# A change to a kernel

A Trainium2 kernel in Tile. Each change is traced through the code before it is run; then its result is given, and at the end why.

## The inputs

From the reference program:

~~~python
D_MODEL = 1024
BATCH = 1
SEQ = 256
DEPTH = 2
N_MIXERS = 2
N_NSA_LAYERS = (DEPTH + 1) // 2
N_DIFF_LAYERS = DEPTH // 2
HEAD_DIM = 64
ROPE_DIM = HEAD_DIM // 4
ROPE_THETA = 500000.0
NSA_HEADS = D_MODEL // HEAD_DIM
NSA_GROUPS = 4
NSA_HPG = NSA_HEADS // NSA_GROUPS
CMP_BLOCK = 32
CMP_STRIDE = 16
CMP_HIDDEN = 2 * HEAD_DIM
SEL_BLOCK = 64
SEL_TOPK = 16
WINDOW = 512
NSA_Q_CHUNK = 64
NSA_Q_W = NSA_HEADS * HEAD_DIM
NSA_KV_W = NSA_GROUPS * HEAD_DIM
NSA_IN = NSA_Q_W + 6 * NSA_KV_W + 3 * NSA_HEADS
DIFF_HEADS = D_MODEL // (2 * HEAD_DIM)
DIFF_V_DIM = 2 * HEAD_DIM
DIFF_W = DIFF_HEADS * 2 * HEAD_DIM
DIFF_IN = 3 * DIFF_W
ATT_BLOCK = 128
D_FF = 4 * D_MODEL
EPS = 1e-6
NEG_INF = -1e30
SEL_FORCE = 1e6
kernel_name = "hybrid_nsa_diffattn_adaln_trunk"
~~~

The reference program's inputs, by name, type and shape:

~~~text
x: float32 [1, 256, 1024]
c: float32 [1, 1024]
positions: int32 [1, 256]
ln_mix_g: float32 [2, 1024]
ln_mlp_g: float32 [2, 1024]
w_ada: float32 [2, 1024, 6144]
b_ada: float32 [2, 6144]
w_mlp_in: float32 [2, 1024, 4096]
w_mlp_out: float32 [2, 4096, 1024]
nsa_w_in: float32 [1, 1024, 2608]
nsa_b_gate: float32 [1, 48]
nsa_q_gain: float32 [1, 64]
nsa_k_gain: float32 [1, 3, 64]
nsa_pe_k: float32 [1, 32, 64]
nsa_w_ck1: float32 [1, 2048, 128]
nsa_w_ck2: float32 [1, 128, 64]
nsa_pe_v: float32 [1, 32, 64]
nsa_w_cv1: float32 [1, 2048, 128]
nsa_w_cv2: float32 [1, 128, 64]
nsa_w_out: float32 [1, 1024, 1024]
diff_w_in: float32 [1, 1024, 3072]
diff_q_gain: float32 [1, 64]
diff_k_gain: float32 [1, 64]
diff_lq1: float32 [1, 64]
diff_lk1: float32 [1, 64]
diff_lq2: float32 [1, 64]
diff_lk2: float32 [1, 64]
diff_subln_g: float32 [1, 128]
diff_w_out: float32 [1, 1024, 1024]
~~~

## The kernel

This version passes the check below. Parts that the changes do not touch are left out, as marked.

~~~python
import math
from contextlib import ExitStack
import concourse.bass as bass
import concourse.tile as tile
from concourse import mybir
from concourse._compat import with_exitstack
F32 = mybir.dt.float32
F32R = mybir.dt.float32r
I32 = mybir.dt.int32
AF = mybir.ActivationFunctionType
ALU = mybir.AluOpType
AX = mybir.AxisListType
PSUM = bass.MemoryType.PSUM
P = 128
D = 1024
KT = D // P
S = 256
DFF = 4096
EPS = 1e-6
NEG = -1e30
LAM_INIT = 0.8 - 0.6 * math.exp(-0.3 * 1)
RND = 12582912.0
INV2PI = 0.15915494309189535
PI2 = (6.28125, 0.0019350051879882812, 3.0199157663446334e-07)
HALF_PI = 1.5707963267948966
@with_exitstack
def body(ctx: ExitStack, tc: tile.TileContext, a):
    nc = tc.nc
    vec, act, pool, pe = nc.vector, nc.scalar, nc.gpsimd, nc.tensor
    cp = ctx.enter_context(tc.tile_pool(name="cp", bufs=1))
    wp = ctx.enter_context(tc.tile_pool(name="wp", bufs=1))
    tp = ctx.enter_context(tc.tile_pool(name="tp", bufs=1))
    ap_ = ctx.enter_context(tc.tile_pool(name="ap", bufs=1))
    sp = ctx.enter_context(tc.tile_pool(name="sp", bufs=1))
    pp = ctx.enter_context(tc.tile_pool(name="pp", bufs=1, space=PSUM))
    def bank(tag="tr"):
        return pp.tile([P, 512], F32, name=tag, tag=tag, bufs={"acc": 4, "sc": 2, "tr": 2}[tag])
    def tmp():
        return tp.tile([P, 512], F32, name="t", tag="t", bufs=8)
    def w4(name, dt=F32):
        return wp.tile([P, 1024], dt, name=name, tag="w", bufs=31)
    def q4():
        return w4("q4").rearrange("p (i s) -> p i s", i=4)
    def z4():
        return w4("z4", F32R).rearrange("p (i s) -> p i s", i=4)
    def small(shape, name, bufs=3, dt=F32):
        return sp.tile(shape, dt, name=name, tag=name, bufs=bufs)
    def split(h, l, src):
        act.copy(h, src)
        vec.tensor_tensor(l, src, h.bitcast(F32), op=ALU.subtract)
    def mm3(out, x, w, start, stop):
        pe.matmul(out, x[0], w[0], start=start, stop=False, skip_group_check=True)
        pe.matmul(out, x[0], w[1], start=False, stop=False, skip_group_check=True)
        pe.matmul(out, x[1], w[0], start=False, stop=stop, skip_group_check=True)
    look, ahead_dma = [3], [16]
    items, units = [], []
    pos = {"dma": 0, "unit": 0}
    def k2(r):
        return r.rearrange("p (k n) -> p k n", k=2)
    def k4(r):
        return r.rearrange("p (k n) -> p k n", k=4)
    def whole(r):
        return r
    def plan(*srcs, n=1024):
        items.append(srcs)
        units.append(("w", len(items) - 1, n))
        return len(units) - 1
    def plan_ada(l, c0, fin):
        st = {}
        for k in range(KT):
            items.append([(whole, a["w_ada"][l, k * P : (k + 1) * P, c0 : c0 + 1024])])
            units.append(("a", len(items) - 1, st, k, fin))
    def plan_ada_pe(src, fin):
        for j in range(4):
            items.append(src(j))
        units.append(("p", len(items) - 4, fin))
    def plan_first(j):
        def src(i):
            w = a["w_ada"][0, 256 * i : 256 * i + 256].rearrange("(k p) n -> p k n", p=P)
            return [((lambda r, e=e: k2(r)[:, :, 256 * e : 256 * e + 256]), w[:, :, c0 : c0 + 256])
                    for e, c0 in enumerate((256 * j, D + 256 * j))]
        def fin(acc):
            cs = ada_cols_pe(acc)
            set_shift(0, 0, 2 * j, cs[:, 0:2])
            set_scale(0, 0, 2 * j, cs[:, 2:4])
        plan_ada_pe(src, fin)
    done = {}
    raws = {}
    def issue(n):
        while pos["dma"] < min(len(items), n):
            i = pos["dma"]
            pos["dma"] += 1
            raws[i] = w4("wr")
            for f, src in items[i]:
                nc.sync.dma_start(f(raws[i]), src)
# ... lines 96 to 133 left out
    def done_to(u, hold=None):
        while pos["unit"] <= u:
            do_unit(hold)
    def use(u):
        ahead = 0
        for v in range(u, len(units)):
            if units[v][0] == "w":
                ahead += 1
                if ahead > look[0] - 1:
                    break
            done_to(v)
        h, l = done.pop(u)
        return lambda c, w: (h[:, c : c + w], l[:, c : c + w])
    def weave(side, fill):
        for n in side:
            for _ in range(n or 0):
                next(fill, None)
        for _ in fill:
            pass
    def chain(*gens):
        for g in gens:
            yield from g
    ident = cp.tile([P, P], F32, name="ident")
    consts = cp.tile([P, 384 + 8 + 34 + 8], F32, name="consts")
# ... lines 158 to 162 left out
    NR = 44
# ... lines 164 to 167 left out
    xt = cp.tile([P, 2, D], F32, name="xt")
# ... lines 169 to 182 left out
    nhalf = cp.tile([P, 1], F32, name="nhalf")
    vec.memset(nhalf, -0.5)
    onesP = cp.tile([P, P], F32, name="onesP")
    vec.memset(onesP, 1.0)
    vec.memset(rows, 0.0)
    condz = cp.tile([P, 8, 32], F32, name="condz")
# ... lines 189 to 191 left out
    def rsqrt_mean(ss, w, shape, name):
        m, r, t = (small(shape, name + c) for c in "mrt")
        vec.tensor_scalar(m, ss, 1.0 / w, EPS, op0=ALU.mult, op1=ALU.add)
        act.activation(t, m, AF.Ln)
        act.activation(r, t, AF.Exp, scale=-0.5)
        vec.tensor_tensor(t, r, r, op=ALU.mult)
        vec.tensor_tensor(t, t, m, op=ALU.mult)
        vec.tensor_scalar(t, t, -0.5, 1.5, op0=ALU.mult, op1=ALU.add)
        vec.tensor_tensor(r, r, t, op=ALU.mult)
        return r
# ... lines 202 to 205 left out
    cex = small([P, 8], "cex", 1)
    act.activation(cex, ccol, AF.Exp, scale=-1.0)
    vec.tensor_scalar(cex, cex, 1.0, None, op0=ALU.add)
    vec.reciprocal(cex, cex)
    cond = cp.tile([P, 8], F32, name="cond")
    vec.tensor_tensor(cond, ccol, cex, op=ALU.mult)
    vec.tensor_copy(condz[:, :, 0], cond)
    modA, modB = {}, {}
    for l in range(2):
        for m in range(2):
            modA[l, m] = cp.tile([P, 8], F32, name=f"mA{l}{m}")
            modB[l, m] = cp.tile([P, 8], F32, name=f"mB{l}{m}")
    gates_row = {}
    def ada_cols_pe(acc):
        bk = bank()
        for b in range(4):
            pe.transpose(bk[:, b * P : (b + 1) * P], acc[:, b * P : (b + 1) * P], ident)
        cs = small([P, 8], "acs", 2)[:, 0:4]
        vec.reduce_sum(cs, bk.rearrange("p (b r s) -> p b r s", b=4, s=32)[:, :, :, 0], axis=AX.X)
        return cs
    def ada_cols(acc):
        bk = bank()
        for c in range(4):
            pe.matmul(bk[32 * c : 32 * c + 32, 0:256], onesP[:, 0:32], acc[:, 256 * c : 256 * c + 256], start=True,
                      stop=True, skip_group_check=True, tile_position=(0, 32 * c))
        row = tmp()[:, 0:256]
        act.copy(row, bk[:, 0:256])
        bk = bank()
# ... lines 234 to 239 left out
    def set_shift(l, m, k0, cs):
        n = cs.shape[1]
        b0 = 48 * l + 24 * m + k0
        vec.tensor_tensor(modB[l, m][:, k0 : k0 + n], cs, bcol[:, b0 : b0 + n], op=ALU.add)
    def set_scale(l, m, k0, cs):
        n = cs.shape[1]
        b0 = 48 * l + 24 * m + 8 + k0
        c0 = 96 + 16 * m + 8 * l + k0
        A = modA[l, m][:, k0 : k0 + n]
        vec.tensor_tensor(A, cs, bcol[:, b0 : b0 + n], op=ALU.add)
        vec.scalar_tensor_tensor(A, A, 1.0, bcol[:, c0 : c0 + n], op0=ALU.add, op1=ALU.mult)
    def fin_shift(l, m):
        return lambda acc: set_shift(l, m, 0, ada_cols(acc))
    def fin_scale(l, m):
        return lambda acc: set_scale(l, m, 0, ada_cols(acc))
    def gate_bias(l, m):
        g = cp.tile([P, D], F32, name="g", tag="g", bufs=1)
        c0 = (2 + 3 * m) * D
        nc.gpsimd.dma_start(g, a["b_ada"][l : l + 1, c0 : c0 + D].to_broadcast([P, D]))
        return g
    def gate_half(g, n, acc):
        bk = bank()
        pe.matmul(bk, onesP, acc, start=True, stop=True)
        ns = slice(n * 512, (n + 1) * 512)
        vec.tensor_tensor(g[:, ns], bk, g[:, ns], op=ALU.add)
    def fin_gate(l, m):
        def f(acc):
            g = gate_bias(l, m)
            for n in range(2):
                gate_half(g, n, acc[:, n * 512 : (n + 1) * 512])
            gates_row[l, m] = g
        return f
    def plan_part_pe(l, m, j):
        g = {}
        def src(n):
            c0 = (3 * m + j) * D + 512 * n
            return lambda i: [(k2, a["w_ada"][l, 256 * i : 256 * i + 256, c0 : c0 + 512]
                               .rearrange("(k p) n -> p k n", p=P))]
        def fin(n):
            def f(acc):
                if j < 2:
                    (set_shift, set_scale)[j](l, m, 4 * n, ada_cols_pe(acc))
                    return
                if n == 0:
                    g[0] = gate_bias(l, m)
                gate_half(g[0], n, acc)
                gates_row[l, m] = g[0]
            return f
        return [lambda n=n: plan_ada_pe(src(n), fin(n)) for n in range(2)]
    def plan_part(l, m, j):
        fin = (fin_shift(l, m), fin_scale(l, m), fin_gate(l, m))[j]
        plan_ada(l, (3 * m + j) * D, fin)
    w_in = a["nsa_w_in"].rearrange("o (k p) n -> p (o k) n", p=P)
    w_dif = a["diff_w_in"].rearrange("o (k p) n -> p (o k) n", p=P)
    w_no = a["nsa_w_out"].rearrange("o (f h i d) n -> (o f) h d i n", f=2, h=2, i=4)
    w_do = a["diff_w_out"].rearrange("o (f i p) n -> p (o f) i n", f=2, i=4)
    def plan_rows(src3, c0, parts=((), (), (), ())):
        us = []
        for i in range(4):
            us.append(plan((k2, src3[:, 2 * i : 2 * i + 2, c0 : c0 + 512])))
            for q in parts[i]:
                q()
        return us
    def plan_nsa_out(f, n):
        return [plan(*[((lambda r, h=h: k2(r[64 * h : 64 * h + 64])), w_no[f, h, :, 2 * e : 2 * e + 2, n * 512 : (n + 1) * 512])
                       for h in range(2)]) for e in range(2)]
    def plan_diff_out(f, n):
        return [plan((k2, w_do[:, f, 2 * e : 2 * e + 2, n * 512 : (n + 1) * 512])) for e in range(2)]
    U = {}
    for k in range(KT):
        if k == 0:
            plan_first(0)
            U["first", 0] = len(units) - 1
        U["kv", k] = [plan((lambda r, n=n: r[:, 0:n], w_in[:, k, c0 : c0 + n]), n=n)
                      for c0, n in ((1024, 1024), (2048, 560))]
        if k in (1, 3, 5):
            plan_first((k + 1) // 2)
            U["first", (k + 1) // 2] = len(units) - 1
    U["q", 0] = plan_rows(w_in, 0)
    g1, h2, c2 = (plan_part_pe(0, m, j) for m, j in ((0, 2), (1, 0), (1, 1)))
    U["q", 1] = plan_rows(w_in, 512, ((), g1[0:1], (), g1[1:2]))
    U["o", 0] = plan_nsa_out(0, 0)
    h2[0]()
    h2[1]()
    U["o", 0] += plan_nsa_out(0, 1)
    c2[0]()
    c2[1]()
    U["o", 1] = plan_nsa_out(1, 0) + plan_nsa_out(1, 1)
    def plan_mlp(l, extra):
        w1 = a["w_mlp_in"][l].rearrange("(k p) n -> p k n", p=P)
        w2 = a["w_mlp_out"][l].rearrange("(f p) n -> p f n", p=P)
        NB = DFF // 512
        def up(b):
            for f2 in range(2):
                c0 = b * 512 + f2 * 256
                U["up", l, b, f2] = [plan((k4, w1[:, 4 * e : 4 * e + 4, c0 : c0 + 256])) for e in range(2)]
        def down(b):
            for n in range(2):
                U["dn", l, b, n] = [plan((k2, w2[:, 4 * b + 2 * e : 4 * b + 2 * e + 2, n * 512 : (n + 1) * 512]))
                                    for e in range(2)]
        up(0)
        for b in range(1, NB):
            up(b)
            if extra and b > 1:
                plan_part(*extra.pop(0))
            down(b - 1)
        down(NB - 1)
    plan_mlp(0, [(0, 1, 2), (1, 0, 0), (1, 0, 1), (1, 1, 0)])
    g1, c2 = (plan_part_pe(1, m, j) for m, j in ((0, 2), (1, 1)))
    fills = {1: g1, 2: c2}
    for j, nm in enumerate(("k", "q", "v", "k", "q", "v")):
        c0 = {"q": 0, "k": 1024, "v": 2048}[nm] + 512 * (j // 3)
        U["d" + nm, j // 3] = plan_rows(w_dif, c0, ((), fills[j][0:1], (), fills[j][1:2]) if j in fills else [()] * 4)
    for f in range(2):
        U["do", f] = plan_diff_out(f, 0) + plan_diff_out(f, 1)
    plan_mlp(1, [(1, 1, 2)])
    def sum_sq(t, n, ss):
        act.activation(tmp(), xt[:, t, n * 512 : (n + 1) * 512], AF.Square, accum_out=ss[:, 0, n : n + 1])
        if n == 0:
            vec.tensor_scalar(ss[:, 1, 0:1], ss[:, 0, 0:1], 1.0 / D, EPS, op0=ALU.mult, op1=ALU.add)
        else:
            vec.scalar_tensor_tensor(ss[:, 1, 1:2], ss[:, 0, 1:2], 1.0 / D, ss[:, 1, 0:1], op0=ALU.mult, op1=ALU.add)
    pows = []
    def norm_rows(t, ss):
        r = small([P, 1], "lnr")
        pows.append(pool.tensor_tensor(r, ss[:, 1, 1:2], nhalf, op=ALU.pow))
        xh = [tmp(), tmp()]
        vec.tensor_scalar(xh[0], xt[:, t, 0:512], r, None, op0=ALU.mult)
        act.mul(xh[1], xt[:, t, 512:1024], r)
        return xh
    bcol = cp.tile([P, P], F32, name="bcol")
    hh = ap_.tile([P, KT, S], F32R, name="hh", tag="hh")
    hl = ap_.tile([P, KT, S], F32R, name="hl", tag="hl")
    hf4 = [w4("hf").rearrange("p (k s) -> p k s", k=4) for _ in range(2)]
    issue(8)
    sss = [small([P, 2, 2], "lnss") for _ in range(2)]
    for t in range(2):
        for n in range(2):
            sum_sq(t, n, sss[t])
# ... lines 379 to 406 left out
    gbg = cp.tile([P, 128], F32, name="gbg")
    for c0, src in ((0, a["nsa_q_gain"][:, 0:16]), (16, a["nsa_k_gain"][0, 1:2, 0:16]), (32, a["nsa_k_gain"][0, 2:3, 0:16]),
                    (48, a["diff_q_gain"][:, 0:16]), (64, a["diff_k_gain"][:, 0:16]), (80, a["nsa_b_gate"])):
        n = src.shape[1]
        nc.gpsimd.dma_start(gbg[:, c0 : c0 + n], src.to_broadcast([P, n]))
    for j, n in enumerate(("diff_lq1", "diff_lq2", "diff_lk1", "diff_lk2")):
        nc.gpsimd.dma_start(rows[40 + j : 41 + j, 0:64], a[n])
    b_kc, b_vc, b_ks = bank("acc"), bank("acc"), bank("acc")
    b_m = [bank("acc"), bank("sc")]
    b_v = [bank("sc"), bank("tr")]
    def modulate(k):
        hk = hf4[k // 4][:, k % 4]
        i = act.activation(hk, hk, AF.Identity, scale=modA[0, 0][:, k : k + 1], bias=modB[0, 0][:, k : k + 1])
        split(hh[:, k], hl[:, k], hk)
        return i
    def kv_products(k):
        wu = [done.pop(u) for u in U["kv", k]]
        def w_(c, n):
            return tuple(z[:, c % 1024 : c % 1024 + n] for z in wu[c // 1024])
        st, sp_ = k == 0, k == KT - 1
        x_ = hh[:, k], hl[:, k]
        for bk, c0 in ((b_kc, 0), (b_vc, 256)):
            for m in range(2):
                mm3(bk[:, m * S : (m + 1) * S], w_(c0 + m * P, P), x_, st and m == 0, sp_)
        yield
        for t in range(2):
            ts = slice(t * P, (t + 1) * P)
            x_ = hh[:, k, ts], hl[:, k, ts]
            mm3(b_ks[:, t * 256 : t * 256 + 256], x_, w_(512, 256), st and t == 0, sp_)
            mm3(b_m[t][:, 0:256], x_, w_(768, 256), st, sp_)
            mm3(b_m[t][:, 256:512], x_, w_(1024, 256), False, sp_)
            mm3(b_v[t][:, 0:304], x_, w_(1280, 304), st, sp_)
        yield
    def rotary():
        ang = small([P, 2, 8], "ang", 1)
# ... lines 442 to 444 left out
        vec.tensor_scalar(kk, ang, INV2PI, RND, op0=ALU.mult, op1=ALU.add)
        vec.tensor_scalar(kk, kk, RND, None, op0=ALU.subtract)
# ... lines 447 to 450 left out
        vec.tensor_tensor(aab, aab, ang, op=ALU.max)
        vec.tensor_scalar(aab, aab, -1.0, HALF_PI, op0=ALU.mult, op1=ALU.add)
        trig = cp.tile([P, 2, 2, 8], F32, name="trig")
# ... lines 454 to 457 left out
    def tables():
        cols = cp.tile([P, NR], F32, name="cols")
# ... lines 460 to 468 left out
        grot = cp.tile([P, 5], F32, name="grot")
        vec.tensor_copy(grot[:, 0:1], cols[:, 33:34])
        vec.tensor_copy(grot[:, 1:5], cols[:, 35:39])
        vec.memset(grot[0:16, :], 1.0)
        vec.memset(grot[64:80, :], 1.0)
        csg = cp.tile([P, 5, 2, 2, 2, 8], F32, name="csg")
        for j in range(5):
            vec.tensor_tensor(csg[:, j].rearrange("p c t r f -> p (c t) r f"),
                              trig.rearrange("p c t f -> p (c t) f")[:, :, None, :].to_broadcast([P, 4, 2, 8]),
                              gr[:, j].rearrange("p (r f) -> p r f", r=2)[:, None].to_broadcast([P, 4, 2, 8]), op=ALU.mult)
        return cols, bg, pe2, gq_full, gk0, subg, grot, csg
    held = []
    done_to(U["first", 0], held)
    done_to(U["kv", 0][0], held)
    while held:
# ... lines 484 to 487 left out
    for k in range(KT):
        g = kv_products(k)
        if k % 2 == 0:
# ... lines 491 to 493 left out
            if k == 4:
                cols, bg, pe2, gq_full, gk0, subg, grot, csg = tables()
            next(g)
            next(g)
            if k < 6:
                done_to(U["first", k // 2 + 1], held)
        elif k < 7:
            next(g)
            held.pop()()
            next(g)
            modulate(k + 1)
            done_to(U["kv", k + 1][-1])
            modulate(k + 2)
        else:
            done_to(U["q", 0][1])
            next(g)
            next(g)
    startup.close()
    ctx.enter_context(tc.issue_after(ld_i.ins))
    def rope(q, j, t, nh):
        q2 = q[:, :, 0:16].rearrange("p h (r f) -> p h r f", r=2)
        A = small([P, 8, 2, 8], "ropeA", 1)[:, 0:nh]
        B = small([P, 8, 2, 8], "ropeB", 1)[:, 0:nh]
        for o, cs in ((A, 0), (B, 1)):
            vec.tensor_tensor(o, q2, csg[:, j, cs, t][:, None, :, :].to_broadcast([P, nh, 2, 8]), op=ALU.mult)
        vec.tensor_tensor(q[:, :, 0:8], A[:, :, 0], B[:, :, 1], op=ALU.subtract)
        vec.tensor_tensor(q[:, :, 8:16], A[:, :, 1], B[:, :, 0], op=ALU.add)
    def head_norms(blocks, j, nh, finish, perm=False, plain=None, fill=1):
        n = nh * 64
        rs, qs = [], []
        for b in blocks:
            sq = tmp()[:, 0:n]
            act.activation(sq, b, AF.Square)
            ss = small([P, 8], "hns")[:, 0:nh]
            vec.reduce_sum(ss, sq.rearrange("p (h d) -> p h d", d=64), axis=AX.X)
            rs.append(rsqrt_mean(ss, 64, [P, nh], f"hn{nh}"))
        yield fill
        for b, r in zip(blocks, rs):
            q = small([P, 512], "qn", 2)[:, 0:n]
            qh, src = (z.rearrange("p (h d) -> p h d", d=64) for z in (q, b))
            if perm:
                for h in range(2):
                    vec.tensor_tensor(qh.rearrange("p (i h) d -> p h i d", h=2)[:, h], src[:, 4 * h : 4 * h + 4],
                                      r[:, 4 * h : 4 * h + 4, None].to_broadcast([P, 4, 64]), op=ALU.mult)
            else:
                vec.tensor_tensor(qh, src, r[:, :, None].to_broadcast([P, nh, 64]), op=ALU.mult)
            qs.append(q)
        yield fill
        if plain is not None:
            for t, q in enumerate(qs):
                bk = bank()
                for i in range(n // P):
                    pe.transpose(bk[:, i * P : (i + 1) * P], q[:, i * P : (i + 1) * P], ident)
                plain(t, bk)
        for t, q in enumerate(qs):
            rope(q.rearrange("p (h d) -> p h d", d=64), j, t, nh)
        yield fill
        for t, q in enumerate(qs):
            bk = bank()
            for i in range(n // P):
                pe.transpose(bk[:, i * P : (i + 1) * P], q[:, i * P : (i + 1) * P], ident)
            finish(t, bk)
    def new_kz():
        k = w4("kz").rearrange("p (g h s) -> p g h s", g=2, h=2)
        for h in range(2):
            pool.memset(k[64 * (1 - h) : 64 * (1 - h) + 64, :, h], 0.0)
        return k
    def to_kz(j, kzs):
        def f(t, bk):
            for i, k in enumerate(kzs):
                for h in range(2):
                    ps_ = slice(64 * h, 64 * h + 64)
                    vec.tensor_scalar(k[ps_, :, h, t * P : (t + 1) * P],
                                      bk[ps_, 2 * i * P : (2 * i + 2) * P].rearrange("p (g s) -> p g s", g=2),
                                      grot[ps_, j : j + 1], None, op0=ALU.mult)
        return f
    def to_q4(dst, gain):
        def f(t, bk):
            act.activation(dst[:, :, t * P : (t + 1) * P], bk.rearrange("p (i s) -> p i s", i=4), AF.Copy, scale=gain)
        return f
    def proj_first(us):
        bks = [bank("acc") for _ in range(2)]
        ws = [use(u) for u in us]
        for t in range(2):
            ts = slice(t * P, (t + 1) * P)
            for k in range(KT):
                mm3(bks[t], (hh[:, k, ts], hl[:, k, ts]), ws[k // 2](k % 2 * 512, 512), k == 0, k == KT - 1)
        return bks
    def proj_rows(us):
        bks = [bank("acc") for _ in range(2)]
        def steps():
            for e, u in enumerate(us):
                w = use(u)
                for k2 in range(2):
                    k = 2 * e + k2
                    for t in range(2):
                        ts = slice(t * P, (t + 1) * P)
                        mm3(bks[t], (hh[:, k, ts], hl[:, k, ts]), w(k2 * 512, 512), k == 0, k == KT - 1)
                yield
        return bks, steps()
    kz = [new_kz() for _ in range(2)]
    vt = [w4("vt") for _ in range(2)]
    vcp = [v[:, 512:1024].rearrange("p (g i d) -> p g i d", g=2, i=4) for v in vt]
    gates = cp.tile([P, 2, 16, 3], F32, name="gates")
    gcmp = cp.tile([P, 2, 16], F32, name="gcmp")
    kcbd = cp.tile([P, 2, 2, 16], F32, name="kcbd")
    pool.memset(kcbd, 0.0)
    kc2 = []
    for bk in (b_kc, b_vc):
        c2 = tmp().rearrange("p (g j) -> p g j", g=4)
        for gp in range(2):
            for h in range(2):
                for par in range(2):
                    src = bk[64 * h : 64 * h + 64, gp * S : gp * S + S].rearrange("p (j r) -> p r j", r=2)[:, par]
                    (act.copy if par else vec.tensor_copy)(c2[64 * par : 64 * par + 64, 2 * gp + h], src)
        kc2.append(c2)
    for br in range(2):
        for t in range(2):
            vps = b_m[t][:, 0:256] if br == 0 else b_v[t][:, 0:256]
            act.copy(vt[t][:, 256 * br : 256 * br + 256], vps)
    def kv_post():
        yield from head_norms([b_ks[:, 0:256], b_ks[:, 256:512]], 1, 4, to_kz(1, kz[0:1]))
        yield from head_norms([b_m[0][:, 256:512], b_m[1][:, 256:512]], 2, 4, to_kz(2, kz[1:2]))
        for t in range(2):
            gz = small([P, 48], "gz", 2)
            vec.tensor_tensor(gz, b_v[t][:, 256:304], bg, op=ALU.add)
            act.activation(gz, gz, AF.Exp, scale=-1.0)
            vec.tensor_scalar(gz, gz, 1.0, None, op0=ALU.add)
            vec.reciprocal(gates[:, t].rearrange("p h j -> p (h j)"), gz)
            vec.tensor_scalar(gcmp[:, t], gates[:, t, :, 0], rowm[:, t : t + 1], None, op0=ALU.mult)
        yield 0
    def compress():
        hb = bank()
        for kv in range(2):
            z = w4("z").rearrange("p (m g c) -> p m g c", m=16, g=4)
            pool.memset(z[:, :, :, 15], 0.0)
            for mh in range(2):
                for g in range(4):
                    vec.tensor_tensor(z[:, 8 * mh : 8 * mh + 8, g, 0:15],
                                      kc2[kv][:, g, 8 * mh : 8 * mh + 120].rearrange("p (c m) -> p m c", m=8),
                                      pe2[kv][:, 8 * mh : 8 * mh + 8][:, :, None].to_broadcast([P, 8, 15]), op=ALU.add)
            zs.append(z)
            yield 0
        for m in range(16):
            for kv in range(2):
                pe.matmul(hb[64 * kv : 64 * kv + 64, 0:P], zs[kv][:, m].rearrange("p g c -> p (g c)"),
                          w1c[2 * kv + m // 8][:, m % 8], start=m == 0, stop=m == 15, skip_group_check=True)
        he = small([P, P], "he", 1)
        act.activation(he, hb[:, 0:P], AF.Exp, scale=-1.0)
        vec.tensor_scalar(he, he, 1.0, None, op0=ALU.add)
        vec.reciprocal(he, he)
        vec.tensor_tensor(he, hb[:, 0:P], he, op=ALU.mult)
        yield 1
        tb = bank()
        pe.transpose(tb[:, 0:P], he, ident)
# ... lines 649 to 651 left out
        vec.tensor_copy(hidv, tb[:, 64:P].rearrange("p (q c) -> p q c", q=2)[:, :, None, :].to_broadcast([P, 2, 4, 32]))
        yield 1
        kb = bank()
        for h in range(2):
            pe.matmul(kb[64 * h : 64 * h + 64, 0:32], w2c[0], hid.rearrange("p (gp h) c -> p h gp c", h=2)[:, h],
                      start=True, stop=True, skip_group_check=True)
        sq = small([P, 32], "csq", 1)
        act.activation(sq, kb[:, 0:32], AF.Square)
        for gp in range(2):
            vb = bank()
            pe.matmul(vb[:, 0:64], hidv[:, gp].rearrange("p i c -> p (i c)"), w2c[1], start=True, stop=True)
            vec.tensor_tensor(vt[gp][:, 512:1024].rearrange("p (e d) -> p e d", e=8),
                              vb[:, 0:64][:, None, :].to_broadcast([P, 8, 64]),
                              own[:, :, None].to_broadcast([P, 8, 64]), op=ALU.mult)
        yield 1
        sb = bank()
        pe.matmul(sb[:, 0:32], bdones, sq, start=True, stop=True)
        rr = rsqrt_mean(sb[:, 0:32], 64, [P, 32], "cr")
        for h in range(2):
            ps_ = slice(64 * h, 64 * h + 64)
            vec.scalar_tensor_tensor(kcbd[ps_, :, h, :], kb[ps_, 0:32].rearrange("p (g c) -> p g c", g=2),
                                     gk0[ps_], rr[ps_].rearrange("p (g c) -> p g c", g=2), op0=ALU.mult, op1=ALU.mult)
        yield 0
    zs = []
    w1c, w2c = [], []
# ... lines 677 to 685 left out
    def cmp_branch(hf, qC):
        bk = bank()
        for i in range(4):
            pe.matmul(bk[32 * i : 32 * i + 32, 0:256], kcbd[:, hf].rearrange("p h c -> p (h c)"), qC[:, i], start=True,
                      stop=True, skip_group_check=True, tile_position=(0, 32 * i))
        sT = tmp()[:, 0:256]
        act.copy(sT, bk[:, 0:256])
        bk = bank()
        for t in range(2):
            pe.transpose(bk[:, t * P : (t + 1) * P], sT[:, t * P : (t + 1) * P], ident)
        sc = tmp()[:, 0:256].rearrange("p (t e c) -> p t e c", t=2, e=8)
        bv = bk[:, 0:256].rearrange("p (t e c) -> p t e c", t=2, e=8)
        mx = small([P, 2, 8], "cmx", 2)
        for t in range(2):
            vec.tensor_tensor(sc[:, t], bv[:, t], mcmp[:, t][:, None, :].to_broadcast([P, 8, 16]), op=ALU.add)
        vec.reduce_max(mx, sc, axis=AX.X)
        vec.tensor_tensor(sc, sc, mx[:, :, :, None].to_broadcast([P, 2, 8, 16]), op=ALU.subtract)
        act.activation(sc, sc, AF.Exp, scale=0.125)
        sm = small([P, 2, 8], "csm", 2)
        vec.reduce_sum(sm, sc, axis=AX.X)
        vec.reciprocal(sm, sm)
        gv = gcmp[:, :, 8 * hf : 8 * hf + 8].rearrange("p t (h i) -> p t i h", h=2)
        smv = sm.rearrange("p t (i h) -> p t i h", h=2)
        for t in range(2):
            vec.tensor_tensor(smv[:, t], smv[:, t], gv[:, t], op=ALU.mult)
        vec.tensor_tensor(sc, sc, sm[:, :, :, None].to_broadcast([P, 2, 8, 16]), op=ALU.mult)
        yield 1 - hf
        bk = bank()
        for t in range(2):
            pe.transpose(bk[:, t * P : (t + 1) * P], sc[:, t].rearrange("p e c -> p (e c)"), ident)
        pc = small([P, S], "pcT", 2)
        act.copy(pc, bk[:, 0:256])
        pcs[hf] = pc
    pcs = {}
    T2 = ((0, slice(0, 128)), (1, slice(128, 384)))
    def score_banks(q, k):
        p0, p1 = bank("sc"), bank("sc")
        pe.matmul(p0[:, 0:256], q[:, 0:P], k[:, :, 0:P], start=True, stop=True)
        pe.matmul(p1, q[:, P:S], k, start=True, stop=True)
        return p0, p1
    def mask_max(bks, pr, mx):
        for t, (bk, w, m) in enumerate(zip(bks, (P, S), (cmask[:, P:], cmask))):
            for h in range(2):
                vec.tensor_tensor_reduce(pr[:, h, T2[t][1]], bk[:, h * w : (h + 1) * w], m, 1.0, -3e38, ALU.add, ALU.max,
                                         mx(h, t))
    class Pair:
        def __init__(s, hf, i, qT):
            s.hf, s.i, s.qT = hf, i, qT
            s.mx, s.nb, s.sm = (small([P, 2, 2, 2], n) for n in ("mx", "nb", "sm"))
            s.pr = ap_.tile([P, 2, 2, 384], F32, name="pr", tag="pr", bufs=2)
            s.pts = {}
        def scores(s, br):
            mask_max(score_banks(s.qT[:, s.i], kz[br][:, s.hf]), s.pr[:, br],
                     lambda h, t: s.mx[:, br, h, t : t + 1])
            vec.tensor_scalar(s.nb[:, br], s.mx[:, br], -0.125, None, op0=ALU.mult)
        def exps(s, br):
            for h in range(2):
                for t, sl in T2:
                    act.activation(s.pr[:, br, h, sl], s.pr[:, br, h, sl], AF.Exp, scale=0.125,
                                   bias=s.nb[:, br, h, t : t + 1], accum_out=s.sm[:, br, h, t : t + 1])
        def norms(s, br):
            vec.reciprocal(s.sm[:, br], s.sm[:, br])
            a0 = 8 * s.hf + s.i
            vec.tensor_tensor(s.sm[:, br], s.sm[:, br],
                              gates[:, :, a0 : a0 + 5 : 4, 1 + br].rearrange("p t h -> p h t"), op=ALU.mult)
        def scale(s, br, h):
            for t, sl in T2:
                vec.tensor_scalar(s.pr[:, br, h, sl], s.pr[:, br, h, sl], s.sm[:, br, h, t : t + 1], None, op0=ALU.mult)
        def trans(s, br, h):
            tb = bank()
            for e in range(3):
                pe.transpose(tb[:, e * P : (e + 1) * P], s.pr[:, br, h, e * P : (e + 1) * P], ident)
            pt = small([P, 384], "pT", 4)
            act.copy(pt, tb[:, 0:384])
            s.pts[br, h] = pt
        def values(s, oh, ol):
            ob = bank()
            g0 = 2 * s.hf
            for br in range(2):
                for h in range(2):
                    vs = slice(256 * br + 64 * (g0 + h), 256 * br + 64 * (g0 + h) + 64)
                    pe.matmul(ob[64 * h : 64 * h + 64, 0:256], vt[0][:, vs], s.pts[br, h][:, 0:256], start=br == 0,
                              stop=False, skip_group_check=True)
                for h in range(2):
                    vs = slice(256 * br + 64 * (g0 + h), 256 * br + 64 * (g0 + h) + 64)
                    pe.matmul(ob[64 * h : 64 * h + 64, P:S], vt[1][:, vs], s.pts[br, h][:, 256:384], start=False,
                              stop=False, skip_group_check=True)
            for h in range(2):
                pe.matmul(ob[64 * h : 64 * h + 64, 0:256], vcp[s.hf][:, h, s.i], pcs[s.hf], start=False, stop=True,
                          skip_group_check=True)
            split(oh[:, s.i], ol[:, s.i], ob[:, 0:256])
    def pairs(hf, qT, prev=None):
        for i in range(4):
            cur = Pair(hf, i, qT)
            cur.scores(0)
            yield 0
            if prev is not None:
                for h in range(2):
                    prev.scale(0, h)
                    prev.trans(0, h)
            cur.scores(1)
            cur.exps(0)
            yield 1 if hf == 0 or i > 0 else 0
            if prev is not None:
                for h in range(2):
                    prev.scale(1, h)
                    prev.trans(1, h)
                yield 0
                prev.values(*o4[prev.hf])
            cur.exps(1)
            cur.norms(0)
            cur.norms(1)
            prev = cur
        left.append(prev)
    def drain(prev):
        yield 1
        for br in range(2):
            for h in range(2):
                prev.scale(br, h)
                prev.trans(br, h)
        yield 1
        prev.values(*o4[prev.hf])
    left = []
    def out_proj(o, us0, us1, g, l, m):
        bks = [[bank("acc") for _ in range(2)] for _ in range(2)]
        def one(f, n, e, w, t):
            for i in (2 * e, 2 * e + 1):
                ts = slice(t * P, (t + 1) * P)
                mm3(bks[t][n], (o[f][0][:, i, ts], o[f][1][:, i, ts]), w((i - 2 * e) * 512, 512), f == 0 and i == 0,
                    f == 1 and i == 3)
        def first():
            for n in range(2):
                for e in range(2):
                    w = use(us0[2 * n + e])
                    for t in range(2):
                        one(0, n, e, w, t)
                    yield
        def second():
            ws = [use(u) for u in us1]
            for t in range(2):
                for n in range(2):
                    for e in range(2):
                        one(1, n, e, ws[2 * n + e], t)
                    yield t, n
        return bks, first(), second()
    def residual(t, n, bk, g):
        ns = slice(n * 512, (n + 1) * 512)
        y = tmp()
        vec.tensor_tensor(y, bk, g[:, ns], op=ALU.mult)
        vec.tensor_tensor(xt[:, t, ns], xt[:, t, ns], y, op=ALU.add)
    def prenorm(l, m, t, ss):
        xh = norm_rows(t, ss)
        ts = slice(t * P, (t + 1) * P)
        for q in range(2):
            bk = bank()
            for j in range(4):
                pe.transpose(bk[:, j * P : (j + 1) * P], xh[q][:, j * P : (j + 1) * P], ident)
            h4 = tmp().rearrange("p (j s) -> p j s", j=4)
            for j in range(4):
                k = 4 * q + j
                act.activation(h4[:, j], bk[:, j * P : (j + 1) * P], AF.Identity, scale=modA[l, m][:, k : k + 1],
                               bias=modB[l, m][:, k : k + 1])
            qs = slice(4 * q, 4 * q + 4)
            vec.tensor_copy(hh[:, qs, ts], h4)
            vec.tensor_tensor(hl[:, qs, ts], h4, hh[:, qs, ts].bitcast(F32), op=ALU.subtract)
    def sublayer_end(steps, bks, g, l, m):
        for t, n in steps:
            if n == 0:
                ss = small([P, 2, 2], "lnss")
            residual(t, n, bks[t][n], gates_row[g])
            sum_sq(t, n, ss)
            if n == 1:
                prenorm(l, m, t, ss)
    def mlp(l):
        NB = DFF // 512
        hid = {}
        acc = [[bank("acc") for _ in range(2)] for _ in range(2)]
        def relu2(bk):
            r = tmp()
            act.activation(r, bk, AF.Relu)
            s2 = tmp()
            act.activation(s2, r, AF.Square)
            return s2
        def up_first(zh, zl):
            ws = [[use(u) for u in U["up", l, 0, f2]] for f2 in range(2)]
            for t in range(2):
                ts = slice(t * P, (t + 1) * P)
# ... lines 873 to 882 left out
        def up(b):
            zh, zl = z4(), z4()
            if b:
                bks = [bank("sc") for _ in range(2)]
            if b == 0:
                up_first(zh, zl)
            else:
                for f2 in range(2):
                    for e, u in enumerate(U["up", l, b, f2]):
                        w = use(u)
                        for k4_ in range(4):
                            k = 4 * e + k4_
                            for f in range(2):
                                mm3(bks[f2][:, f * S : (f + 1) * S], w(k4_ * 256 + f * P, P), (hh[:, k], hl[:, k]),
                                    k == 0 and f == 0, k == KT - 1)
                    fs = slice(2 * f2, 2 * f2 + 2)
                    split(zh[:, fs].rearrange("p f s -> p (f s)"), zl[:, fs].rearrange("p f s -> p (f s)"),
                          relu2(bks[f2]))
            hid[b] = (zh, zl)
        def down_part(b, zs, t, n, e, w):
            ts = slice(t * P, (t + 1) * P)
            for f in (2 * e, 2 * e + 1):
                mm3(acc[t][n], (zs[0][:, f, ts], zs[1][:, f, ts]), w((f - 2 * e) * 512, 512), b == 0 and f == 0,
                    b == NB - 1 and f == 3)
        def down(b):
            zs = hid.pop(b)
            for n in range(2):
                for e, u in enumerate(U["dn", l, b, n]):
                    w = use(u)
                    for t in range(2):
                        down_part(b, zs, t, n, e, w)
        def last():
            zs = hid.pop(NB - 1)
            ws = [[use(u) for u in U["dn", l, NB - 1, n]] for n in range(2)]
            for t in range(2):
                for n in range(2):
                    for e in range(2):
                        down_part(NB - 1, zs, t, n, e, ws[n][e])
                    yield t, n
        look[0], ahead_dma[0] = 6, 14
        up(0)
        for b in range(1, NB):
            up(b)
            down(b - 1)
        return acc, last()
    look[0], ahead_dma[0] = 4, 10
    bq0, g0 = proj_rows(U["q", 0])
    weave(chain(kv_post(), compress()), g0)
    o4 = [(z4(), z4()) for _ in range(2)]
    bq1, g1 = proj_rows(U["q", 1])
    qT0, qC0 = q4(), q4()
    weave(chain(head_norms(bq0, 0, 8, to_q4(qT0, grot[:, 0:1]), True, to_q4(qC0, gq_full)), cmp_branch(0, qC0),
                pairs(0, qT0)), g1)
    qT1, qC1 = q4(), q4()
    bks, first, second = out_proj(o4, U["o", 0], U["o", 1], None, 0, 1)
    weave(chain(head_norms(bq1, 0, 8, to_q4(qT1, grot[:, 0:1]), True, to_q4(qC1, gq_full), 0), cmp_branch(1, qC1),
                pairs(1, qT1, left.pop()), (x for _ in range(1) for x in drain(left.pop()))), first)
    sublayer_end(second, bks, (0, 0), 0, 1)
    acc, last = mlp(0)
    sublayer_end(last, acc, (0, 1), 1, 0)
    look[0], ahead_dma[0] = 5, 10
    o4 = [(z4(), z4()) for _ in range(2)]
    lp = small([64, 2], "lp", 1)
    vec.tensor_tensor(lp, cols[0:64, 40:42], cols[0:64, 42:44], op=ALU.mult)
    lps = bank()
    pe.matmul(lps[:, 0:2], onesP[0:64, :], lp, start=True, stop=True)
    le = small([P, 2], "le", 1)
    act.activation(le, lps[:, 0:2], AF.Exp)
    nlam = cp.tile([P, 1], F32, name="nlam")
    vec.tensor_tensor(nlam, le[:, 0:1], le[:, 1:2], op=ALU.subtract)
    vec.tensor_scalar(nlam, nlam, LAM_INIT, -1.0, op0=ALU.add, op1=ALU.mult)
    class Head:
        def __init__(s, h, qT):
            s.h, s.i, s.qT = h, h % 4, qT
            s.mx, s.nb, s.sm = (small([P, 2, 2], n) for n in ("dmx", "dnb", "dsm"))
            s.pr = ap_.tile([P, 2, 2, 384], F32, name="pr", tag="pr", bufs=2)[:, 0]
        def scores(s):
            mask_max(score_banks(s.qT[:, s.i], kz[s.h // 2][:, s.h % 2]), s.pr, lambda c, t: s.mx[:, t, c : c + 1])
            vec.tensor_scalar(s.nb, s.mx, -0.125, None, op0=ALU.mult)
        def exps(s):
            for c in range(2):
                for t, sl in T2:
                    act.activation(s.pr[:, c, sl], s.pr[:, c, sl], AF.Exp, scale=0.125, bias=s.nb[:, t, c : c + 1],
                                   accum_out=s.sm[:, t, c : c + 1])
        def combine(s):
            vec.reciprocal(s.sm, s.sm)
            vec.tensor_scalar(s.sm[:, :, 1], s.sm[:, :, 1], nlam, None, op0=ALU.mult)
            for t, sl in T2:
                vec.tensor_scalar(s.pr[:, 0, sl], s.pr[:, 0, sl], s.sm[:, t, 0:1], None, op0=ALU.mult)
                vec.scalar_tensor_tensor(s.pr[:, 0, sl], s.pr[:, 1, sl], s.sm[:, t, 1:2], s.pr[:, 0, sl],
                                         op0=ALU.mult, op1=ALU.add)
        def trans(s):
            tb = bank()
            for e in range(3):
                pe.transpose(tb[:, e * P : (e + 1) * P], s.pr[:, 0, e * P : (e + 1) * P], ident)
            s.pt = small([P, 384], "pT", 4)
            act.copy(s.pt, tb[:, 0:384])
        def values(s):
            ob = bank()
            hs = slice(s.h * P, (s.h + 1) * P)
            pe.matmul(ob[:, 0:P], s.pt[:, 0:P], vt[0][:, hs], start=True, stop=True)
            pe.matmul(ob[:, P:S], s.pt[:, P : 2 * P], vt[0][:, hs], start=True, stop=False)
            pe.matmul(ob[:, P:S], s.pt[:, 2 * P : 3 * P], vt[1][:, hs], start=False, stop=True)
            sq = tmp()[:, 0:P]
            ss = small([P, 2], "dss")
            for t in range(2):
                act.activation(sq, ob[:, t * P : (t + 1) * P], AF.Square, accum_out=ss[:, t : t + 1])
            r = rsqrt_mean(ss, 128, [P, 2], "dn")
            s.on = small([P, 512], "qn", 2)[:, 0:256].rearrange("p (t d) -> p t d", t=2)
            for t in range(2):
                vec.tensor_scalar(s.on[:, t], ob[:, t * P : (t + 1) * P], r[:, t : t + 1], None, op0=ALU.mult)
        def finish(s):
            bk = bank()
            for t in range(2):
                pe.transpose(bk[:, t * P : (t + 1) * P], s.on[:, t], ident)
            oh, ol = (z[:, s.i] for z in o4[s.h // 4])
            act.activation(oh, bk[:, 0:256], AF.Copy, scale=subg)
            vec.scalar_tensor_tensor(ol, bk[:, 0:256], subg, oh.bitcast(F32), op0=ALU.mult, op1=ALU.subtract)
    def heads(hs, qT, fill):
        live = []
        for h in list(hs) + [None] * 3:
            live.insert(0, Head(h, qT) if h is not None else None)
            del live[4:]
            c = live + [None] * (4 - len(live))
            if c[0]:
                c[0].scores()
            if c[1]:
                c[1].combine()
                c[1].trans()
            if c[0]:
                c[0].exps()
            yield fill
            if c[3]:
                c[3].finish()
            if c[2]:
                c[2].values()
    def v_evac(j, bks):
        for t in range(2):
            act.copy(vt[t][:, 512 * j : 512 * j + 512], bks[t])
        yield 0
    kz = [new_kz() for _ in range(4)]
    vt = [w4("vt") for _ in range(2)]
    bk0 = proj_first(U["dk", 0])
    bq0, gq = proj_rows(U["dq", 0])
    weave(head_norms(bk0, 4, 8, to_kz(4, kz[0:2])), gq)
    bv0, gv = proj_rows(U["dv", 0])
    qT0 = q4()
    weave(head_norms(bq0, 3, 8, to_q4(qT0, grot[:, 3:4])), gv)
    bk1, gk = proj_rows(U["dk", 1])
    weave(v_evac(0, bv0), gk)
    bq1, gq = proj_rows(U["dq", 1])
    bq1s = bq1
    weave(chain(head_norms(bk1, 4, 8, to_kz(4, kz[2:4])), heads(range(0, 2), qT0, 1)), gq)
    bv1, gv = proj_rows(U["dv", 1])
    qT1 = q4()
    weave(chain(head_norms(bq1, 3, 8, to_q4(qT1, grot[:, 3:4])), heads(range(2, 4), qT0, 1)), gv)
    bks, first, second = out_proj(o4, U["do", 0], U["do", 1], None, 1, 1)
    weave(chain(v_evac(1, bv1), heads(range(4, 8), qT1, 1)), first)
    sublayer_end(second, bks, (1, 0), 1, 1)
    acc, last = mlp(1)
    ov = a["out"].rearrange("o (t p) d -> p (o t) d", p=P)
    for t, n in last:
        residual(t, n, acc[t][n], gates_row[1, 1])
        ns = slice(n * 512, (n + 1) * 512)
        nc.sync.dma_start(ov[:, t, ns], xt[:, t, ns])
def shape_constants():
    import numpy as np
    c = np.zeros((P, 512 + 8 + 34 + 8), np.float32)
    c[:, 0:128] = np.eye(P)
    p = np.arange(P)
    c[:, 256:384] = np.where(p[None, :] <= p[:, None], 0.0, NEG)
    c[:, 384:512] = (p[None, :] // 64) == (p[:, None] // 64)
    c[:, 512:520] = np.float32(500000.0) ** (-np.arange(0, 16, 2, dtype=np.float32) / np.float32(16))
    for t in range(2):
        tok = t * P + p
        for j in range(16):
            ok = (16 * j + 31 <= tok) & (j < 15)
            c[:, 520 + 16 * t + j] = np.where(ok, 0.0, NEG)
        c[:, 552 + t] = tok >= 31
    for e in range(8):
        c[:, 554 + e] = (p // 32 == e % 4) & (p // 16 % 2 == e // 4)
    return c
_INS = ['x', 'c', 'positions', 'ln_mix_g', 'ln_mlp_g', 'w_ada', 'b_ada', 'w_mlp_in', 'w_mlp_out', 'nsa_w_in',
# ... lines 1066 to 1068 left out
def kernel(**inputs):
    import numpy as np
    import concourse.bacc as bacc
    from concourse.bass_utils import run_bass_kernel_spmd
    nc = bacc.Bacc("TRN2", target_bir_lowering=False, num_devices=1)
    arrays, args = {}, {}
    def add(name, arr):
        arrays[f"in_{name}_dram"] = arr
        args[name] = nc.dram_tensor(f"in_{name}_dram", arr.shape, mybir.dt.from_np(arr.dtype),
                                    kind="ExternalInput").ap()
# ... lines 1079 to 1081 left out
    args["out"] = nc.dram_tensor("out_0_dram", (1, S, D), F32, kind="ExternalOutput").ap()
# ... lines 1083 to 1087 left out
~~~

## The check

Each version is built for the chip and then run in the instruction-level simulator with its race detector on. The run must end, and the outputs must be finite and agree with the reference within bounds. A version can fail by a data race, a semaphore race, a deadlock, NaN or inf, wrong values, a read of memory that it has not written, or a refusal by the build. The simulator fills memory that was never written with NaN and refuses most reads of bytes that still belong to an earlier tile. Tile gives a tile its slot at its first write; tiles of one tag take their slots in the order in which the code first writes them, while other ready work may be reordered; a deadlock over slots is found when the kernel is built.

## Change 1, to the kernel above

~~~diff
--- before.py
+++ after.py
@@ -303,8 +303,8 @@
     def plan_nsa_out(f, n):
         return [plan(*[((lambda r, h=h: k2(r[64 * h : 64 * h + 64])), w_no[f, h, :, 2 * e : 2 * e + 2, n * 512 : (n + 1) * 512])
                        for h in range(2)]) for e in range(2)]
-    def plan_diff_out(f, n):
-        return [plan((k2, w_do[:, f, 2 * e : 2 * e + 2, n * 512 : (n + 1) * 512])) for e in range(2)]
+    def plan_diff_out(f, n, e):
+        return plan((k2, w_do[:, f, 2 * e : 2 * e + 2, n * 512 : (n + 1) * 512]))
     U = {}
     for k in range(KT):
         if k == 0:
@@ -350,8 +350,8 @@
     for j, nm in enumerate(("k", "q", "v", "k", "q", "v")):
         c0 = {"q": 0, "k": 1024, "v": 2048}[nm] + 512 * (j // 3)
         U["d" + nm, j // 3] = plan_rows(w_dif, c0, ((), fills[j][0:1], (), fills[j][1:2]) if j in fills else [()] * 4)
-    for f in range(2):
-        U["do", f] = plan_diff_out(f, 0) + plan_diff_out(f, 1)
+    U["do", 0] = [plan_diff_out(0, n, e) for e in range(2) for n in range(2)]
+    U["do", 1] = [plan_diff_out(1, n, e) for n in range(2) for e in range(2)]
     plan_mlp(1, [(1, 1, 2)])
     def sum_sq(t, n, ss):
         act.activation(tmp(), xt[:, t, n * 512 : (n + 1) * 512], AF.Square, accum_out=ss[:, 0, n : n + 1])
@@ -563,9 +563,9 @@
             for i, k in enumerate(kzs):
                 for h in range(2):
                     ps_ = slice(64 * h, 64 * h + 64)
-                    vec.tensor_scalar(k[ps_, :, h, t * P : (t + 1) * P],
-                                      bk[ps_, 2 * i * P : (2 * i + 2) * P].rearrange("p (g s) -> p g s", g=2),
-                                      grot[ps_, j : j + 1], None, op0=ALU.mult)
+                    act.activation(k[ps_, :, h, t * P : (t + 1) * P],
+                                   bk[ps_, 2 * i * P : (2 * i + 2) * P].rearrange("p (g s) -> p g s", g=2), AF.Copy,
+                                   scale=grot[ps_, j : j + 1])
         return f
     def to_q4(dst, gain):
         def f(t, bk):
@@ -806,7 +806,7 @@
         yield 1
         prev.values(*o4[prev.hf])
     left = []
-    def out_proj(o, us0, us1, g, l, m):
+    def out_proj(o, us0, us1, by_n=True):
         bks = [[bank("acc") for _ in range(2)] for _ in range(2)]
         def one(f, n, e, w, t):
             for i in (2 * e, 2 * e + 1):
@@ -814,12 +814,12 @@
                 mm3(bks[t][n], (o[f][0][:, i, ts], o[f][1][:, i, ts]), w((i - 2 * e) * 512, 512), f == 0 and i == 0,
                     f == 1 and i == 3)
         def first():
-            for n in range(2):
-                for e in range(2):
-                    w = use(us0[2 * n + e])
-                    for t in range(2):
-                        one(0, n, e, w, t)
-                    yield
+            for j, u in enumerate(us0):
+                n, e = (j // 2, j % 2) if by_n else (j % 2, j // 2)
+                w = use(u)
+                for t in range(2):
+                    one(0, n, e, w, t)
+                yield
         def second():
             ws = [use(u) for u in us1]
             for t in range(2):
@@ -934,7 +934,7 @@
     weave(chain(head_norms(bq0, 0, 8, to_q4(qT0, grot[:, 0:1]), True, to_q4(qC0, gq_full)), cmp_branch(0, qC0),
                 pairs(0, qT0)), g1)
     qT1, qC1 = q4(), q4()
-    bks, first, second = out_proj(o4, U["o", 0], U["o", 1], None, 0, 1)
+    bks, first, second = out_proj(o4, U["o", 0], U["o", 1])
     weave(chain(head_norms(bq1, 0, 8, to_q4(qT1, grot[:, 0:1]), True, to_q4(qC1, gq_full), 0), cmp_branch(1, qC1),
                 pairs(1, qT1, left.pop()), (x for _ in range(1) for x in drain(left.pop()))), first)
     sublayer_end(second, bks, (0, 0), 0, 1)
@@ -998,10 +998,10 @@
             oh, ol = (z[:, s.i] for z in o4[s.h // 4])
             act.activation(oh, bk[:, 0:256], AF.Copy, scale=subg)
             vec.scalar_tensor_tensor(ol, bk[:, 0:256], subg, oh.bitcast(F32), op0=ALU.mult, op1=ALU.subtract)
-    def heads(hs, qT, fill):
+    def heads(qTs):
         live = []
-        for h in list(hs) + [None] * 3:
-            live.insert(0, Head(h, qT) if h is not None else None)
+        for h in list(range(8)) + [None] * 3:
+            live.insert(0, Head(h, qTs[h // 4]) if h is not None else None)
             del live[4:]
             c = live + [None] * (4 - len(live))
             if c[0]:
@@ -1011,11 +1011,16 @@
                 c[1].trans()
             if c[0]:
                 c[0].exps()
-            yield fill
+            yield 1
             if c[3]:
                 c[3].finish()
             if c[2]:
                 c[2].values()
+    def take(g, n):
+        for _ in range(n):
+            f = next(g, None)
+            if f is not None:
+                yield f
     def v_evac(j, bks):
         for t in range(2):
             act.copy(vt[t][:, 512 * j : 512 * j + 512], bks[t])
@@ -1028,16 +1033,17 @@
     bv0, gv = proj_rows(U["dv", 0])
     qT0 = q4()
     weave(head_norms(bq0, 3, 8, to_q4(qT0, grot[:, 3:4])), gv)
+    qTs = [qT0]
+    hd = heads(qTs)
     bk1, gk = proj_rows(U["dk", 1])
-    weave(v_evac(0, bv0), gk)
+    weave(chain(v_evac(0, bv0), take(hd, 2)), gk)
     bq1, gq = proj_rows(U["dq", 1])
-    bq1s = bq1
-    weave(chain(head_norms(bk1, 4, 8, to_kz(4, kz[2:4])), heads(range(0, 2), qT0, 1)), gq)
+    weave(chain(head_norms(bk1, 4, 8, to_kz(4, kz[2:4])), take(hd, 2)), gq)
     bv1, gv = proj_rows(U["dv", 1])
-    qT1 = q4()
-    weave(chain(head_norms(bq1, 3, 8, to_q4(qT1, grot[:, 3:4])), heads(range(2, 4), qT0, 1)), gv)
-    bks, first, second = out_proj(o4, U["do", 0], U["do", 1], None, 1, 1)
-    weave(chain(v_evac(1, bv1), heads(range(4, 8), qT1, 1)), first)
+    qTs.append(q4())
+    weave(chain(head_norms(bq1, 3, 8, to_q4(qTs[1], grot[:, 3:4])), take(hd, 2)), gv)
+    bks, first, second = out_proj(o4, U["do", 0], U["do", 1], False)
+    weave(chain(v_evac(1, bv1), take(hd, 9)), first)
     sublayer_end(second, bks, (1, 0), 1, 1)
     acc, last = mlp(1)
     ov = a["out"].rearrange("o (t p) d -> p (o t) d", p=P)
~~~

### Trace

1. The diff, hunk by hunk.
- `plan_diff_out(f, n, e)` returns one unit instead of a list; the source slice is unchanged.
- `U["do", 0]` is planned e outer, n inner; `U["do", 1]` keeps n outer.
- `to_kz`: the write of `k` from the "tr" bank `bk` moves from `vec.tensor_scalar` to `act.activation(..., AF.Copy, scale=grot[ps_, j : j + 1])`.
- `out_proj` loses three unused arguments and gains `by_n`; `first()` derives (n, e) from j.
- The NSA call uses the default `by_n=True`.
- `heads(qTs)` is one generator over heads 0..7 and three drain trips, yielding 1.
- `take(g, n)` pulls n yields.
- The layer-1 schedule takes 2, 2, 2, 9 yields; it touches `kz`, `vt`, `qTs`, `o4`, tags "pr", "pT", "qn", "w", "acc", "sc", "tr".

2. Weight order. `U["do", 0]` holds (e,n) = (0,0), (0,1), (1,0), (1,1). With `by_n=False`, j=1 gives n=1, e=0 and j=2 gives n=0, e=1, matching. `start` is `f == 0 and i == 0`, which belongs to e=0, and each bank `bks[t][n]` sees e=0 before e=1. `second` indexes `ws[2 * n + e]`, matching `U["do", 1]`. For NSA, (j//2, j%2) reproduces `us0[2 * n + e]`. Units are still consumed in plan order.

3. `to_kz` on ScalarE. The input is fp32 PSUM at partitions 0 or 64, the output fp32 SBUF on the same partitions, the scale a [64,1] SBUF pointer on the same partitions. The Trainium skill, "ScalarE activation tables: per-element evaluation and per-set limits", states that scale may be a per-partition SBUF pointer with PSUM or SBUF operands; it notes special operand handling for Copy but names no ban on scale. `grot` is written in `tables()` at k=4, before any `to_kz`. The zero half of `k` comes from `pool.memset` on the other 64 partitions. ScalarE is now the only reader of `bk`, and Tile orders it after the transposes. fma(x, scale, 0) equals the earlier product.

4. Generator timing. Trip i runs scores(i), combine and trans(i-1), exps(i), then yields; on the next resume it runs finish(i-3), values(i-2), then trip i+1 up to its yield. `take` stops after the n-th `next` without resuming.
- W1 (`gk`): `v_evac(0)`, trips 0, 1. The tail of trip 0 is empty.
- W2 (`gq`): `head_norms(bk1)`, tail 1 (empty), trip 2, tail 2 = values(0), trip 3.
- W3 (`gv`): `head_norms(bq1)`, tail 3 = finish(0), values(1); trip 4; tail 4 = finish(1), values(2); trip 5.
- W4 (`first`): `v_evac(1)`, then tail 5 onward.
There are 11 trips; 6 yields are taken before W4, 5 remain. `take(hd, 9)` resumes a sixth time, which runs tail 10 = finish(7), and then gets None. All eight heads finish before `second`.

5. Are head inputs written first? Head 4 is built in trip 4, after `qTs.append(q4())`, and after `head_norms(bq1)` has run its `finish` loop, since `chain` exhausts it first. scores(h) reads `kz[h // 2]`: heads 0..3 use `kz[0:2]`, written in the first weave; heads 4, 5 use `kz[2]`, written in W2. values(h) reads `vt[.][:, h*128 : h*128+128]`: h ≤ 3 lies in columns 0:512 from `v_evac(0)`; values(4) is tail 6, in W4 after `v_evac(1)`. No early read.

6. Does `first` read `o4[0]` before finish writes it? `v_evac` yields 0, so no fill. Resume 1 runs finish(2), values(3), trip 6, then fill j=0 (e=0) reading i=0,1, both finished in W3. Resume 2 runs finish(3), values(4), trip 7, then j=1 (e=0). Resume 3 is followed by j=2 (e=1), reading i=2,3, with finish(3) already traced. j=3 follows resume 4. The e-outer order covers the read.

7. Tag "qn", 2 slots, shared by `head_norms` and `s.on`. Is an `on` tile live while `head_norms` takes both slots? W2's `head_norms(bk1)` runs before values(0), so none is live then. values(0) writes `on0` in W2 (tail 2): `s.on = small([P, 512], "qn", 2)...`. Its only reader is `pe.transpose(bk[...], s.on[:, t], ident)` in finish(0), tail 3, which is traced in W3 after `head_norms(bq1, 3, 8, ...)`. So `on0` holds one slot when `head_norms(bq1)` does `q = small([P, 512], "qn", 2)` twice. Block 0's q (qa) takes the free slot. Block 1's q (qb) needs `on0` or qa released.

8. Can either be released without qb? qa is read by rope(t=0), by four transposes into a "tr" bank, then done. On data alone, rope(qa) and its transposes do not depend on qb. `on0` is read by finish(0)'s transposes, which depend only on values(0) plus a "tr" bank. Other ready work may be reordered, but tiles of one tag are first written in code order. "tr" order in W3: TA (transposes of qa), TB (transposes of qb), then finish(0)'s bank. finish(0)'s bank comes after TB, which needs qb, so `on0` cannot be released first. That leaves qa.

9. Path through qa. rope(qa) uses `ropeA`/`ropeB` with bufs=1, t=0 first; the previous ones were released in W2. TA needs a "tr" slot. Earlier "tr" tiles: trans(1)'s `tb`, values(0)'s `ob`, trans(2)'s `tb`, all read within W2 (`act.copy(s.pt, ...)`, the squares, the write of `on0`). TA therefore gets a slot, its transposes read qa, and qa is released. qb is then written, rope(qb), TB, finish(0) follow. In code order qb's write on VectorE precedes rope(qa), so this works only because the scheduler may run ready work past a write waiting for a slot. qb also holds `bq1[1]` ("acc") and its `r`; the fill matmuls into `bv1` use the two slots freed by `bk1`, so none waits on qb. No cycle on the stated rules.

10. After that: tail 3 runs finish(0) before values(1); `on1` finds slots free. In W4 finish(i-3) precedes values(i-2), so at most two are live.

11. Tags held across weave boundaries. "pr" (2): scores(i) allocates while pr(i-1) is live; pr(i-2) was released by trans in trip i-1. `head_norms` uses no "pr". "pT" (4): pt(h) lives from trip h+1 to tail h+2, two live. `dmx`, `dnb`, `dsm` (3): dsm(h) ends at combine, two live. "sc" (2): both banks are read by `mask_max` in the same trip. "acc" (4): `bk1` with `bq0` freed, `bq1` after `bv0` is evacuated, `bv1` after `bk1`; out_proj's four need `bv1` evacuated, which opens W4. `tmp` tiles do not span head yields.

12. Tag "w" (31). `kz`, `vt`, `o4[0]`, both q tiles were already live together; `qT0` now ends at scores(3) in W2, earlier. `o4[0]` is first written later (W3 instead of W2), and as writes of one tag follow code order this lowers pressure. `do_unit` is left out, so the prefetch count cannot be formed.

13. Weighing. Indices, operands and first writes close in steps 2 to 6. The riskiest access is the second `small([P, 512], "qn", 2)` in `head_norms(bq1)` while `on0` is live. It is closed by `pe.transpose(bk[:, i * P : (i + 1) * P], q[:, i * P : (i + 1) * P], ident)` for t=0, which frees qa with no dependence on qb. A slot deadlock at build is the remaining risk if reordering fails there. The forecast is a pass.

Verdict before the run: it passes the check (chance of passing: 66 in 100).

### Result

The version passed the check.

## Why change 1 passed

A near version read memory that it had not written, or went out of bounds:

~~~text
RuntimeError: Attempt to read data for sbuf tensor z4_4378 (id: 727) accessed memory that's potentially conflicting with
  - wl_4982 (line 41, id: 858)
~~~

From that version to this one (the hunks that bear on the fault; 3 others are left out):

~~~diff
--- before.py
+++ after.py
@@ -351,6 +351,6 @@
         c0 = {"q": 0, "k": 1024, "v": 2048}[nm] + 512 * (j // 3)
         U["d" + nm, j // 3] = plan_rows(w_dif, c0, ((), fills[j][0:1], (), fills[j][1:2]) if j in fills else [()] * 4)
-    for f in range(2):
-        U["do", f] = plan_diff_out(f, 0) + plan_diff_out(f, 1)
+    U["do", 0] = [plan_diff_out(0, n, e) for e in range(2) for n in range(2)]
+    U["do", 1] = [plan_diff_out(1, n, e) for n in range(2) for e in range(2)]
     plan_mlp(1, [(1, 1, 2)])
     def sum_sq(t, n, ss):
@@ -815,10 +815,10 @@
                     f == 1 and i == 3)
         def first():
-            for n in range(2):
-                for e in range(2):
-                    w = use(us0[2 * n + e])
-                    for t in range(2):
-                        one(0, n, e, w, t)
-                    yield
+            for j, u in enumerate(us0):
+                n, e = (j // 2, j % 2) if by_n else (j % 2, j // 2)
+                w = use(u)
+                for t in range(2):
+                    one(0, n, e, w, t)
+                yield
         def second():
             ws = [use(u) for u in us1]
@@ -1037,11 +1037,11 @@
     hd = heads(qTs)
     bk1, gk = proj_rows(U["dk", 1])
-    weave(chain(v_evac(0, bv0), take(hd, 1)), gk)
+    weave(chain(v_evac(0, bv0), take(hd, 2)), gk)
     bq1, gq = proj_rows(U["dq", 1])
     weave(chain(head_norms(bk1, 4, 8, to_kz(4, kz[2:4])), take(hd, 2)), gq)
     bv1, gv = proj_rows(U["dv", 1])
     qTs.append(q4())
-    weave(chain(head_norms(bq1, 3, 8, to_q4(qTs[1], grot[:, 3:4])), take(hd, 1)), gv)
-    bks, first, second = out_proj(o4, U["do", 0], U["do", 1], None, 1, 1)
+    weave(chain(head_norms(bq1, 3, 8, to_q4(qTs[1], grot[:, 3:4])), take(hd, 2)), gv)
+    bks, first, second = out_proj(o4, U["do", 0], U["do", 1], False)
     weave(chain(v_evac(1, bv1), take(hd, 9)), first)
     sublayer_end(second, bks, (1, 0), 1, 1)
~~~

The weak place is `first()` reading `o4[0]` while the head pipeline is still writing it. `finish` writes `z[:, s.i] for z in o4[s.h // 4]` only after the yield of trip h+3, and `one` with e=0 reads columns i=0 and i=1. The rule comes from the code and the message: a read traced before its write does not wait for it, and bytes of a "w" slot not yet rewritten still belong to the earlier tile.

The near version took 1, 2, 1 yields, four in all. The first resume in the last weave ran finish(0) only, then the fill read i=0 and i=1. Column i=1 likely still held bytes of `wl_4982`; the message names `z4_4378` but not the column.

With `take(hd, 2)` three times, six yields are taken, so finish(0) and finish(1) are traced in the `gv` weave. finish(2) and finish(3) follow on resumes 1 and 2, and e=1 is first read after resume 3. The counts are the cure. The e-outer order alone would still read i=1 at j=0 (not run). With the new counts the n-outer order would read i=2, 3 after resume 2, also in time (not run). In the kernel before the change, `heads(range(2, 4), qT0, 1)` drained fully before `first` began.

On a chip. No chip run of this version is shown, and a pass in the simulator leaves that open.

The trace in hindsight. Steps 4 and 6 decided it; their counts hold (11 trips, 6 yields taken, 5 left, finish(7) on the sixth resume). Step 6 ends on the wrong line: "The e-outer order covers the read". The `take(hd, 2)` counts cover it, since finish(3) is traced on resume 2, before any e=1 fill in either order. Step 13 ranked the "qn" slot above this read. The result settles that the build finds no slot deadlock with `on0` live across `head_norms(bq1, ...)`, and that it accepts the `AF.Copy` in `to_kz`. Step 3 closed that on "names no ban on scale" and missed the direct evidence: the passing kernel already uses `AF.Copy` with a pointer scale in `to_q4`. Step 12 rested on the left-out `do_unit`, and its "lowers pressure" was a guess.

To carry over. When a pipelined generator is cut into pieces and woven with its consumer, count the yields taken and list, for each consumer step, the columns it reads and the resume on which their write is traced. Code after a yield runs only on the next resume.
